# A change to a kernel

A Trainium2 kernel in raw Bass. Each change is traced through the code before it is run; then its result is given, and at the end why.

## The inputs

From the reference program:

~~~python
D_MODEL = 2048
BATCH = 1
SEQ = 256
DEPTH = 2
N_MIXERS = 2
N_HEADS = 16
HEAD_DIM = D_MODEL // N_HEADS
Q_BLOCK = 128
CONV_WIDTH = 3
D_FF = 4 * D_MODEL
N_MOD = 6
RMS_EPS = 1e-6
FORGET_BIAS_CENTER = 3.0
kernel_name = 'fox_shortconv_hybrid_adaln'
_drawn_inputs = setup_inputs
def setup_inputs(seed: int = 0) -> dict:
    key = jax.random.key(seed)
    ks = jax.random.split(key, 16)
    D = D_MODEL
    n_fox = (DEPTH + 1) // 2
    n_conv = DEPTH // 2
    nrm = lambda k, shape, fan_in, mult=1.0: jax.random.normal(k, shape, jnp.float32) * (mult * fan_in ** -0.5)
    return {
        'x': jax.random.normal(ks[0], (BATCH, SEQ, D), jnp.float32),
        'c': jax.random.normal(ks[1], (BATCH, D), jnp.float32),
        'ada_w': nrm(ks[2], (DEPTH, D, N_MOD * D), D, 0.5),
        'ada_b': 0.01 * jax.random.normal(ks[3], (DEPTH, N_MOD * D), jnp.float32),
        'norm_mix': 1.0 + 0.02 * jax.random.normal(ks[4], (DEPTH, D), jnp.float32),
        'norm_mlp': 1.0 + 0.02 * jax.random.normal(ks[5], (DEPTH, D), jnp.float32),
        'fox_w_in': nrm(ks[6], (n_fox, D, 3 * D + N_HEADS), D),
        'fox_b_f': FORGET_BIAS_CENTER + 0.1 * jax.random.normal(ks[7], (n_fox, N_HEADS), jnp.float32),
        'fox_w_out': nrm(ks[8], (n_fox, D, D), D),
        'conv_w_in': nrm(ks[9], (n_conv, D, 3 * D), D),
        'conv_w': nrm(ks[10], (n_conv, CONV_WIDTH, D), CONV_WIDTH),
        'conv_w_out': nrm(ks[11], (n_conv, D, D), D),
        'mlp_w_up': nrm(ks[12], (DEPTH, D, D_FF), D),
        'mlp_w_down': nrm(ks[13], (DEPTH, D_FF, D), D_FF),
        'final_norm': 1.0 + 0.02 * jax.random.normal(ks[14], (D,), jnp.float32),
    }
def setup_inputs(seed=0):
    import zlib
    import numpy as np
    out = dict(_drawn_inputs(seed))
    spreads = {}
    factors = {'norm_mix': 4.547, 'norm_mlp': 4.27, 'fox_b_f': 64.0, 'final_norm': 7.657}
    for name, (base, spread) in spreads.items():
        noise = np.random.default_rng([zlib.crc32(name.encode()), seed]).standard_normal(out[name].shape)
        drawn = base * np.exp(spread * noise) if base else spread * noise
        out[name] = __import__('jax').numpy.asarray(drawn.astype(out[name].dtype))
    for name, factor in factors.items():
        out[name] = (out[name] * factor).astype(out[name].dtype)
    return out
~~~

## The kernel

This version passes the check below. Parts that the changes do not touch are left out, as marked.

~~~python
from contextlib import ExitStack
import concourse.bass as bass
from concourse import mybir
F32 = mybir.dt.float32
F32R = mybir.dt.float32r
ACT = mybir.ActivationFunctionType
ALU = mybir.AluOpType
AX = mybir.AxisListType
P = 128
D = 2048
T = 256
H = 16
DH = D // H
FF = 4 * D
# ... lines 15 to 18 left out
KC = D // P
TT = T // P
NU = 512
NB = NU // P
NG = D // NU
QK = 4
NQ = KC // QK
EK = 2
NE = KC // EK
WR = 4
SLICES = FF // D
# ... lines 30 to 33 left out
U_CONV = U_MLP0 + 2 * NG * SLICES
U_OUT1 = U_CONV + 3 * NG
U_MLP1 = U_OUT1 + NG
R_OUT0, R_MLP0, R_OUT1, R_MLP1 = 0, NG, NG * (1 + SLICES), NG * (2 + SLICES)
PARTS = [(0, 0), (0, 1), (0, 2), (0, 3), (0, 4), (0, 5), (1, 0), (1, 1), (1, 3), (1, 2), (1, 4), (1, 5)]
SH_MIX0, SC_MIX0, _, SH_MLP0, SC_MLP0, _, SH_MIX1, SC_MIX1, SH_MLP1, _, SC_MLP1, _ = range(12)
GATE = {(0, 2): 0, (0, 5): 1, (1, 2): 2, (1, 5): 3}
A_START = 2 * NG
# ... lines 42 to 44 left out
A_CONV = A_MLP0 + 4 * NG
A_MLP1 = A_CONV + 2 * NG
# ... lines 47 to 49 left out
DENSE = [2] * 8
LIGHT = [1] * 8
MOST = [2, 2, 2, 2, 2, 2, 1, 1]
HALF = [2, 1, 2, 1, 2, 1, 2, 1]
NONE = [0] * 8
def plan(counts):
    first, done, ends = [], 0, []
    for per_slot in counts:
        row = []
        for s in per_slot:
            row.append((done, done + s))
            done += s
            while len(ends) < done // KC:
                ends.append(len(first) * NE + len(row) - 1)
        first.append(row)
# ... lines 65 to 71 stand in the diff
    with ctx:
        def sb(name, shape, dt=F32):
            return ctx.enter_context(nc.sbuf_tensor(name, shape, dt))
        def sem(name):
            return ctx.enter_context(nc.semaphore(name))
        def over(tensors):
            with ExitStack() as shared:
                return [shared.enter_context(nc.sbuf_tensor(*t)) for t in tensors]
        start_ring, xnT, vrow, upto, wf, wf_hi, wf_lo = over([
# ... lines 81 to 89 stand in the diff
        vs = sb("vs", [P, TT, 2, NU], F32R)
        mid = sb("mid", [P, KC, 2, T], F32R)
        final_row, y = over([("final_row", [P, D], F32), ("y", [P, TT, D], F32)])
        h = sb("h", [P, KC, 2, T], F32R)
        nf_row, = over([("nf_row", [P, NB, T], F32R)])
        hb = sb("hb", [P, 2, EK, T])
# ... lines 96 to 99 left out
        xr = sb("xr", [P, TT, D])
        raw = sb("raw", [P, NQ, QK, NU])
        w_hi = sb("w_hi", [P, WR, EK, NU], F32R)
        w_lo = sb("w_lo", [P, WR, EK, NU], F32R)
        acc = sb("acc", [P, 2, NU])
        scratch = sb("scratch", [P, 2, TT, NU])
        flat = scratch[:, :, :, :].rearrange("p s a n -> p (s a n)")
        prob0 = flat[:, 0:NB * P].rearrange("p (j t) -> p j t", j=NB)
# ... lines 108 to 113 stand in the diff
        ones = sb("ones", [P, P])
        ones_r = sb("ones_r", [P, P], F32R)
        vcol = sb("vcol", [P, 4, VROWS])
        c_col = sb("c_col", [P, KC])
        ca = sb("ca", [P, KC])
        ce = sb("ce", [P, 2, KC])
# ... lines 120 to 126 left out
        row_sum = sb("row_sum", [P, TT, NB])
# ... lines 128 to 136 left out
        ps = ctx.enter_context(nc.psum_tensor("ps", [P, 8, NU], F32))
        SUM = 7
        MIX_GAIN = [vcol[:, 0, KC * (1 + l):KC * (2 + l)] for l in range(2)]
        MLP_GAIN = [vcol[:, 0, KC * (3 + l):KC * (4 + l)] for l in range(2)]
        ada_bias = vcol[:, 1:3, :].rearrange("p a n -> p (a n)")
        taps = vcol[:, 3, 0:3 * KC]
# ... lines 143 to 173 left out
        evacuated = [sem(f"evacuated{i}") for i in range(2)]
# ... lines 175 to 203 left out
        gated0 = sem("gated0")
        added0 = sem("added0")
        added = sem("added")
        relu = sem("relu")
        relu2 = sem("relu2")
# ... lines 209 to 215 stand in the diff
        conv_gated = sem("conv_gated")
        conv_hi = sem("conv_hi")
        conv_ready = sem("conv_ready")
        final_step = sem("final_step")
        y_ready = [sem(f"y_ready{i}") for i in range(TT)]
        y_ready_act = [sem(f"y_ready_act{i}") for i in range(TT)]
# ... lines 222 to 224 left out
        class Unit:
            def __init__(self, u, par, before):
                self.u, self.par, self.before = u, par, before
            def chan(self):
                return ps[:, 2 * self.par:2 * self.par + 2, :].rearrange("p b (j t) -> p (b j) t", t=T)
            def tok(self):
                return ps[:, 2 * self.par:2 * self.par + 2, :]
        def at(u):
            return Unit(u, u % 2, u // 2)
        def at_mlp(base, s, n):
            return Unit(base + 2 * NG * s + n, n % 2, base // 2 + NG * s + n // 2)
        def quarter(w, row0, q, col, width=NU):
            return w.rearrange("(k p) n -> p k n", p=P)[:, ds(row0 + QK * q, QK), ds(col, width)]
        def ada_quarter(i, q):
            b, n = ADA[i]
            layer, part = PARTS[b]
            return quarter(ada_w[layer], 0, q, D * part + NU * n)
        def cols(n):
            return slice(NU * n, NU * (n + 1))
# ... lines 244 to 255 stand in the diff
            sp.dma_start(vrow[0:KC, 0, :], c.rearrange("b (k p) -> (b k) p", p=P)).then_inc(c_arrived, 16)
            def unit(u, w, row0, col, qs_=range(NQ), first=False):
                for q in qs_:
                    if not first:
                        sp.wait_ge(split_ready, NE * (u - 1) + 2 * q + 2)
                    sp.dma_start(raw[:, q], quarter(w, row0, q, col)).then_inc(raw_arrived[q], 16)
# ... lines 262 to 270 left out
            def mlp(l, base):
                with sp.Fori(0, SLICES) as s:
                    for n in range(NG):
                        unit(base + 2 * NG * s + n, mlp_w_up[l], 0, D * s + NU * n)
                    for n in range(NG):
                        unit(base + 2 * NG * s + NG + n, mlp_w_down[l], KC * s, NU * n)
            for u in range(1, 3 * NG):
                unit(u, fox_w_in[0], 0, D * (u % 3) + NU * (u // 3))
            for n in range(NG):
                unit(U_OUT0 + n, fox_w_out[0], 0, NU * n)
            mlp(0, U_MLP0)
            for i in range(3 * NG):
                unit(U_CONV + i, conv_w_in[0], 0, D * (i % 3) + NU * (i // 3))
            for n in range(NG):
                unit(U_OUT1 + n, conv_w_out[0], 0, NU * n)
            mlp(1, U_MLP1)
            for a in range(TT):
                sp.wait_ge(y_ready[a], 1)
                sp.dma_start(out[0].rearrange("(a p) n -> p a n", p=P)[:, a, 0:D // 2],
                             y[:, a, 0:D // 2]).then_inc(out_written, 16)
            sp.wait_ge(out_written, 16 * 2 * TT)
        @block.gpsimd
        def _(pool):
            pool.memset(ident[:, :], 0.0).then_inc(const_ready, 1)
# ... lines 295 to 300 left out
            for m in (ident, ident_r):
# ... lines 302 to 308 left out
            for t in range(NQ * (A_END - A_START)):
# ... lines 310 to 312 left out
                else:
                    pool.wait_ge(ada_steps, QK * (t - 1))
# ... lines 315 to 319 left out
        def _(pe):
            mm = nc.tensor.matmul
            turn = nc.tensor.transpose
            def chan_pair(un, e, rhs):
                for kk in range(EK):
# ... lines 325 to 327 left out
                    for j in range(NB):
                        o = ps[:, 2 * un.par + j // 2, T * (j % 2):T * (j % 2 + 1)]
# ... lines 330 to 334 left out
            def tok_pair(un, e, lhs, blocks=range(TT)):
                for kk in range(EK):
                    k = EK * e + kk
                    hi, lo = w_hi[:, e % WR, kk, :], w_lo[:, e % WR, kk, :]
                    for a in blocks:
                        o = ps[:, 2 * un.par + a, :]
# ... lines 341 to 345 left out
            def pairs(un, src, multiply=chan_pair, ready=None, after=None, es=range(NE)):
                for e in es:
                    if e == 0 and not (isinstance(un.u, int) and un.u < 2):
                        pe.wait_ge(evacuated[un.par], un.before)
                    pe.wait_ge(split_ready, NE * un.u + e + 1)
                    if ready is not None:
                        ready(e)
                    multiply(un, e, src).then_inc(split_used, 1)
                    if after is not None and e in after:
                        after[e]()
            def by_block(un, src, ready=None, after=None):
                pairs(un, src, tok_pair, ready=ready, after=after, es=range(NE // 2))
                for e in range(NE // 2, NE):
                    pe.wait_ge(split_ready, NE * un.u + e + 1)
                    if ready is not None:
                        ready(e)
                    last = tok_pair(un, e, src, [0])
                last.then_inc(block0_done, 1)
                for e in range(NE // 2, NE):
                    tok_pair(un, e, src, [1]).then_inc(split_used, 1)
# ... lines 366 to 375 left out
            def sums(table, first, n, is_gate, extra=None):
                hooks = {}
                for e in range(NE):
                    calls = []
                    if NE * n + e in table:
                        i = table[NE * n + e]
                        calls.append(lambda i=i: ada_sum(first + i, i % 2, is_gate(i)))
                    if extra is not None and e in extra:
                        calls.append(extra[e])
                    if calls:
                        hooks[e] = lambda calls=calls: [f() for f in calls]
                return hooks
            pe.wait_ge(const_ready, 11)
            pe.wait_ge(c_arrived, 16)
            turn(ps[:, 4, 0:KC], vrow[0:KC, 0, :], ident[0:KC, 0:KC]).then_inc(c_turned, 1)
# ... lines 391 to 423 left out
            def h_chunks(i):
                return lambda e: pe.wait_ge(h_ready, NE * i + e + 1)
# ... lines 426 to 460 left out
            def scores(g):
                pe.wait_ge(evacuated[(3 * g) % 2], (3 * g) // 2 + 1)
                pe.wait_ge(evacuated[(3 * g + 1) % 2], (3 * g + 1) // 2 + 1)
# ... lines 464 to 477 left out
            def turn_probs(g):
                pe.wait_ge(norm_p, 3 * g + 3)
                for j in range(NB):
                    o = ps[:, 4 + j // 2, T * (j % 2):T * (j % 2 + 1)]
                    turn(o[:, 0:P], prob0[:, j, :], ident[:, :])
                    turn(o[:, P:T], prob1[:, j, 0:P], ident[:, :])
                    last = turn(ps[:, 6, P * j:P * (j + 1)], prob1[:, j, P:T], ident[:, :])
                last.then_inc(turned, 1)
            def mix_values(g):
                u = 3 * g + 2
                pe.wait_ge(pt_ready, 2 * g + 2)
                pe.wait_ge(evacuated[u % 2], u // 2 + 1)
# ... lines 490 to 499 left out
            for u in range(1, 3 * NG):
                g, t = u // 3, u % 3
                if t == 0:
                    extra = {2: lambda: mix_values(g - 1)}
                elif t == 1:
                    extra = None if g else {0: forget_logits, 4: forget_turn, 6: forget_sums}
                else:
                    extra = {1 if g else 2: lambda: scores(g), 7: lambda: turn_probs(g)}
                pairs(at(u), h, tok_pair if t == 2 else chan_pair, after=sums(QKV_SUM, A_START, u, qkv_gate, extra))
            def mid_chunks(sem_, n):
                return lambda e: e % 2 or pe.wait_ge(sem_, n + e // 2 + 1)
            for n in range(NG):
                hooks = sums(QKV_SUM, A_START, U_OUT0 + n, qkv_gate, None if n else {2: lambda: mix_values(NG - 1)})
                if n == NG - 1:
                    by_block(at(U_OUT0 + n), mid, after=hooks)
                else:
                    pairs(at(U_OUT0 + n), mid, tok_pair, ready=None if n else mid_chunks(attn_ready, 0), after=hooks)
            def turn_pair(i, e, blocks=range(TT)):
                for a in blocks:
                    pe.wait_ge((scaled0, scaled1)[a], NQ * (i - 1) + e // 2 + 1)
                    for j in range(EK):
                        last = turn(ps[:, 4 + 2 * (e % 2) + j, P * a:P * (a + 1)],
                                    scratch[:, (e // 2) % 2, a, P * (EK * (e % 2) + j):P * (EK * (e % 2) + j + 1)], ident[:, :])
                if 1 in blocks:
                    last.then_inc(h_turned, 1)
            def norm(i):
                pe.wait_ge(mod_ready, (0, A_MLP0, A_CONV, A_MLP1)[i])
# ... lines 527 to 530 left out
            def next_pair(i):
                return {e: (lambda e=e: turn_pair(i, e + 2)) for e in range(NE - 2)}
            def turn_hidden(n, hid):
                pe.wait_ge(relu2, hid + 1)
                pe.wait_ge(hid_ready, hid)
                for j in range(NB):
                    for a in range(TT):
                        last = turn(ps[:, 4 + j // 2, T * (j % 2) + P * a:T * (j % 2) + P * (a + 1)],
                                    scratch[:, n % 2, a, P * j:P * (j + 1)], ident[:, :])
                last.then_inc(hid_turned, 1)
            def mlp_slice(base, s, l, first_ada=None, is_gate=False, norm_i=None):
                for n in range(2 * NG):
                    un = at_mlp(base, s, n)
                    extra = next_pair(norm_i) if norm_i is not None and n == 0 else None
                    if 0 < n <= NG:
                        extra = {2: lambda: turn_hidden(n - 1, NG * SLICES * l + NG * s + n - 1)}
                    hooks = extra if first_ada is None else sums(SLICE_SUM, first_ada, n, lambda i: is_gate, extra)
                    if n < NG:
                        pairs(un, h, tok_pair, ready=h_chunks(norm_i) if norm_i is not None and n == 0 else None, after=hooks)
                        continue
                    ready = mid_chunks(hid_ready, NG * SLICES * l + NG * s) if n == NG else None
                    if n == 2 * NG - 1:
                        by_block(un, mid, after=hooks)
                    else:
                        pairs(un, mid, tok_pair, ready=ready, after=hooks)
            norm(1)
            mlp_slice(U_MLP0, 0, 0, A_MLP0, True, norm_i=1)
            with pe.Fori(1, SLICES - 1) as s:
# ... lines 559 to 569 stand in the diff
                    pairs(at(U_OUT1 + n), mid, tok_pair, ready=None if n else mid_chunks(conv_ready, 0), after=hooks)
            norm(3)
            mlp_slice(U_MLP1, 0, 1, A_MLP1, True, norm_i=3)
            with pe.Fori(1, SLICES - 1) as s:
                mlp_slice(U_MLP1, s, 1)
            mlp_slice(U_MLP1, SLICES - 1, 1)
        @block.scalar
        def _(act):
            op = nc.scalar.activation
            def split(u, i):
# ... lines 580 to 583 left out
                op(w_hi[:, e % WR], raw[:, e // 2, EK * (e % 2):EK * (e % 2 + 1)], ACT.Copy).then_inc(hi_ready, 1)
            def split_first(e):
# ... lines 586 to 589 left out
                op(w_hi[:, e % WR], raw[:, e // 2, EK * (e % 2):EK * (e % 2 + 1)], ACT.Copy).then_inc(hi_ready, 1)
            def body(un, first=None, after=None, last=False):
                for i in range(NE):
# ... lines 593 to 596 left out
                    if after is not None and i in after:
                        after[i]()
# ... lines 599 to 613 left out
            act.dma_start(wf[:, :, :], fox_w_in[0].rearrange("(k p) n -> p k n", p=P)[:, :, 3 * D:3 * D + H]).then_inc(wf_arrived, 16)
            act.wait_ge(c_step, 1)
            op(ce[:, 0, :], c_col[:, :], ACT.Exp, scale=-1.0).then_inc(c_exp, 1)
            def square(i, n, a):
                count = i * TT * NG + TT * n + a
                if count:
                    act.wait_ge(squared, count)
# ... lines 621 to 633 left out
            def scale_x(m):
# ... lines 635 to 637 left out
                for a in range(TT):
                    op(scratch[:, m % 2, a, :], xr[:, a, cols(m)], ACT.Copy, scale=inv[:, a:a + 1]).then_inc(x_scaled, 1)
            def copy_x(m):
                act.wait_ge(x_turned, m + 1)
                op(xnT[:, NB * m:NB * (m + 1), :],
                   ps[:, 2 + 2 * (m % 2):4 + 2 * (m % 2), :].rearrange("p b (j t) -> p (b j) t", t=T),
                   ACT.Copy).then_inc(x_copied, 1)
# ... lines 645 to 653 left out
            op(wf_hi[:, :, :], wf[:, :, :], ACT.Copy).then_inc(wf_split, 1)
            def high(i, e):
                act.wait_ge(mod_even, NE * i + e + 1)
                op(h[:, EK * e:EK * (e + 1), 0, :], hb[:, e % 2, :, :], ACT.Copy).then_inc(h_hi, 1)
            def start_pair(e):
# ... lines 659 to 665 left out
                for j in range(EK):
                    k = EK * e + j
                    last = op(hb[:, e % 2, j, :], xnT[:, k, :], ACT.Identity, scale=gain[:, k:k + 1],
# ... lines 669 to 677 left out
            def forget_half():
                act.wait_ge(f_done, 1)
                op(f_half, ps[0:H, 4, T:2 * T], ACT.Copy).then_inc(f_act, 1)
# ... lines 681 to 685 left out
            def forget_rows():
                act.wait_ge(f_done, 3)
                op(nf_hi[:, :], ps[0:H, 6, 0:T], ACT.Copy, scale=-1.0).then_inc(f_act, 1)
# ... lines 689 to 700 left out
            def exps(g):
                act.wait_ge(max_step, 4 * g + 4)
                for j in range(NB):
                    for b in range(TT):
                        src = ps[:, 6, P * j:P * (j + 1)] if b == 0 else ps[:, 4 + j // 2, T * (j % 2):T * (j % 2 + 1)]
                        op(prob0[:, j, :] if b == 0 else prob1[:, j, :], src, ACT.Exp, bias=exp_bias[:, b, j:j + 1],
                           accum_out=row_sum[:, b, j:j + 1]).then_inc(exp_done, 1)
            def round_probs(g):
                act.wait_ge(turned, g + 1)
                op(pa_hi, ps[:, 4:6, :].rearrange("p b (j t) -> p (b j) t", t=T), ACT.Copy).then_inc(pt_hi_ready, 1)
                op(pb_hi, ps[:, 6, :].rearrange("p (j t) -> p j t", t=P), ACT.Copy).then_inc(pt_hi_ready, 1)
            def round_attn(g):
                act.wait_ge(pv_done, g + 1)
                op(mid[:, NB * g:NB * (g + 1), 0, :], ps[:, 4:6, :].rearrange("p b (j t) -> p (b j) t", t=T),
                   ACT.Copy).then_inc(attn_hi, 1)
            def round_qkv(u):
# ... lines 717 to 719 left out
                if t == 2:
                    op(vs[:, :, 0, :], un.tok(), ACT.Copy).then_inc(qkv_hi, 1)
                else:
                    act.wait_ge(pv_done, g)
                    op((qs, ks)[t][:, :, 0, :], un.chan(), ACT.Copy, scale=SCALE if t == 0 else 1.0).then_inc(qkv_hi, 1)
            for u in range(3 * NG):
                g, t = u // 3, u % 3
                after = {}
                if u == 0:
                    pass
                elif t == 0:
                    after = {0: lambda: round_probs(g - 1), 1: lambda: load_nf(g), 3: lambda: round_attn(g - 1)}
                elif t == 1 and g == 0:
                    after = {1: forget_half, 2: forget_log, 7: forget_rows}
                elif t == 2:
                    after = {4: lambda: exps(g)}
# ... lines 736 to 748 left out
            def residual(un, n, r0, norm_i=None, after=None, last=False):
                hooks = dict(after or {})
                if norm_i is not None and n:
                    hooks[2] = lambda: [square_after(norm_i, r0, n - 1, a) for a in range(TT)]
                if n < NG - 1:
                    body(un, None, hooks)
                    return
                for i in range(WR):
                    split(un.u, i)
                    if i in hooks:
                        hooks[i]()
                if norm_i is not None:
                    act.wait_ge(added0, r0 // NG + 1)
                    square(norm_i, n, 0)
                if not last:
                    split(un.u, 4)
                if norm_i is not None:
                    take_root(norm_i, 0)
                if norm_i is not None and not last:
                    scale0(norm_i, 0)
                    scale0(norm_i, 1)
                if not last:
                    split(un.u, 5)
                if norm_i is not None:
                    act.wait_ge(added, r0 + NG)
                    square(norm_i, n, 1)
                    take_root(norm_i, 1)
                if last:
                    return
                split(un.u, 6)
                if norm_i is not None:
                    norm_pair(norm_i, 0)
                split(un.u, 7)
                if norm_i is not None:
                    norm_pair(norm_i, 1)
                    scale0(norm_i, 2)
                    norm_pair(norm_i, 2)
            def scale0(i, m):
# ... lines 787 to 789 left out
                op(scratch[:, m % 2, 0, :], xr[:, 0, cols(m)], ACT.Copy, scale=inv[:, 0:1]).then_inc(scaled0, 1)
            def norm_pair(i, e):
# ... lines 792 to 799 left out
                op(hb[:, e % 2, 0, :], ps[:, 4 + 2 * (e % 2), 0:T], ACT.Identity, scale=gain[:, k:k + 1],
# ... lines 801 to 806 left out
            def load_gate(layer, part, n_added):
                act.wait_ge(added, n_added)
                act.dma_start(gate[:, :], ada_b[layer:layer + 1, D * part:D * (part + 1)].broadcast_to([P, D])
                              ).then_inc(gate_arrived, 16)
            def first_gate():
                round_attn(NG - 1)
                act.dma_start(gate[:, :], ada_b[0:1, 2 * D:3 * D].broadcast_to([P, D])).then_inc(gate_arrived, 16)
            for n in range(NG):
                residual(at(U_OUT0 + n), n, R_OUT0, 1,
                         None if n else {0: lambda: round_probs(NG - 1), 3: first_gate})
            def hidden(un, n, hid, n_added):
                half = scratch[:, n % 2, :, :]
# ... lines 819 to 822 left out
                op(half, un.tok(), ACT.Relu).then_inc(evacuated[un.par], 1)
                act.wait_ge(evacuated[un.par], un.before + 1)
                op(half, half, ACT.Square).then_inc(relu2, 1)
            def round_hidden(n, hid):
                act.wait_ge(hid_turned, hid + 1)
                op(mid[:, NB * n:NB * (n + 1), 0, :], ps[:, 4:6, :].rearrange("p b (j t) -> p (b j) t", t=T),
                   ACT.Copy).then_inc(hid_hi, 1)
            def mlp_slice(base, s, l, norm_before=None, gate_part=None, norm_after=None, last=False):
                hid = SLICES * NG * l + NG * s
                r0 = (R_MLP0, R_MLP1)[l] + NG * s
                for n in range(NG):
                    un = at_mlp(base, s, n)
                    hooks = {7: lambda: hidden(un, n, hid + n, r0)}
                    if n == 0 and norm_before is not None:
                        hooks.update(rest_of_norm(norm_before))
                        hooks[5] = lambda: load_gate(l, gate_part, r0)
                    if n:
                        hooks[3] = lambda: round_hidden(n - 1, hid + n - 1)
                    body(un, None, hooks)
                for n in range(NG):
# ... lines 843 to 847 left out
                    residual(at_mlp(base, s, NG + n), n, r0, norm_after, final, last=last and n == NG - 1)
            def load_final():
                act.dma_start(final_row[:, :], final_norm.rearrange("(o n) -> o n", o=1).broadcast_to([P, D])
                              ).then_inc(final_arrived, 16)
            mlp_slice(U_MLP0, 0, 0, norm_before=1, gate_part=5)
            with act.Fori(1, SLICES - 1) as s:
                mlp_slice(U_MLP0, s, 0)
            mlp_slice(U_MLP0, SLICES - 1, 0, norm_after=2)
            def conv_copy(i):
# ... lines 857 to 869 stand in the diff
                op(mid[:, NB * g:NB * (g + 1), 0, :], conv_y, ACT.Copy).then_inc(conv_hi, 1)
            for i in range(3 * NG):
                g, t = i // 3, i % 3
                hooks = {}
                if i == 0:
# ... lines 875 to 885 stand in the diff
            mlp_slice(U_MLP1, SLICES - 1, 1, norm_after=4, last=True)
            for a in range(TT):
                act.wait_ge(inv_ready, TT * 4 + a + 1)
                act.wait_ge(final_step, NG - 1 + a + 1)
                op(y[:, a, D // 2:D], y[:, a, D // 2:D], ACT.Copy, scale=inv[:, a:a + 1]).then_inc(y_ready_act[a], 1)
                act.wait_ge(y_ready_act[a], 1)
                act.dma_start(out[0].rearrange("(a p) n -> p a n", p=P)[:, a, D // 2:D], y[:, a, D // 2:D]).then_inc(out_written, 16)
        @block.vector
        def _(dve):
# ... lines 895 to 902 left out
            def ada_step(k, slot, src, col, steps, count):
                if k == 0:
                    v.tensor_scalar(acc[:, slot, :], src, ca[:, col:col + 1], None, ALU.mult).then_inc(steps, 1)
                else:
                    dve.wait_ge(steps, count)
                    v.scalar_tensor_tensor(acc[:, slot, :], src, ca[:, col:col + 1], acc[:, slot, :],
                                           ALU.mult, ALU.add).then_inc(steps, 1)
            def ada(i0, steps):
                for step in range(*steps):
# ... lines 912 to 914 left out
                    q = k // QK
                    if k % QK == 0:
                        dve.wait_ge(ada_arrived[q % 2], 16 * (2 * (i0 + i - A_START) + q // 2 + 1))
                    ada_step(k, i % 2, ada_raw[:, q % 2, k % QK, :], k, ada_steps, KC * (i0 + i - A_START) + k)
            def store_columns(i, col, bank, summed):
                dve.wait_ge(*summed)
                v.tensor_tensor(mod[:, ds(col, NB)], ps[:, bank, 0:NB], bias_of(col), ALU.add).then_inc(mod_ready, 1)
            def bias_of(col):
                return ada_bias[:, ds(col, NB)]
            def ada_store(i, col):
                store_columns(i, col, SUM, (ada_summed, i - A_START + 1))
            def gate_store(i, n, n_gate):
                dve.wait_ge(ada_summed, i - A_START + 1)
                dve.wait_ge(gate_arrived, 16 * n_gate)
                v.tensor_tensor(gate[:, cols(n)], ps[:, SUM, :], gate[:, cols(n)], ALU.add).then_inc(mod_ready, 1)
            def body(un, first=None, after=None, steps=None, i0=0, last=False):
                for i in range(NE):
# ... lines 932 to 935 left out
                    if after is not None and i in after:
                        after[i]()
# ... lines 938 to 946 left out
            def inverse_rms(a, calls):
# ... lines 948 to 950 left out
                if n == 1:
                    stat(v.scalar_tensor_tensor(root2[:, a], root[:, a], ms[:, a], root[:, a], ALU.mult, ALU.mult))
                else:
                    stat(v.tensor_tensor(root2[:, a], root[:, a], root[:, a], ALU.mult))
                    stat(v.tensor_tensor(root2[:, a], root2[:, a], ms[:, a], ALU.mult))
                stat(v.tensor_scalar(root2[:, a], root2[:, a], -0.5, 1.5, ALU.mult, ALU.add))
                v.tensor_tensor(inv[:, a], root[:, a], root2[:, a], ALU.mult).then_inc(inv_ready, n)
# ... lines 958 to 960 left out
            v.tensor_scalar(ce[:, 1, :], ce[:, 0, :], 1.0, None, ALU.add).then_inc(c_step, 1)
# ... lines 962 to 964 left out
            v.tensor_tensor(ca[:, :], c_col[:, :], ce[:, 0, :], ALU.mult).then_inc(c_step, 1)
            dve.wait_ge(c_step, 4)
            def start_tile(i, q):
# ... lines 968 to 971 left out
                for j in range(START_DVE):
                    ada_step(START_DVE * q + j, i % 2, start_ring[:, t % RING, j, :], QK * q + j, start_steps,
# ... lines 974 to 977 left out
            def gain_of(i, n, scale, gains):
                c0 = slice(NB * n, NB * (n + 1)) if n is not None else slice(0, KC)
                v.scalar_tensor_tensor(gain[:, c0], mod[:, KC * scale + c0.start:KC * scale + c0.stop], 1.0, gains[:, c0],
                                       ALU.add, ALU.mult).then_inc(gain_ready, 1)
# ... lines 982 to 989 left out
            def start_stats():
                dve.wait_ge(squared, TT * NG)
                stat(v.tensor_reduce(ss_part[:, :], ss[:, :, :], AX.X, ALU.add))
# ... lines 993 to 1016 left out
            def forget_logits():
                dve.wait_ge(f_act, 1)
                v.scalar_tensor_tensor(f_z, ps[0:H, 4, 0:T], bf[:, 0:1], f_half, ALU.add, ALU.add).then_inc(f_step, 1)
                dve.wait_ge(f_step, 1)
                v.scalar_tensor_tensor(f_e, f_z, -1.0, f_z, ALU.mult, ALU.min).then_inc(f_step, 1)
# ... lines 1022 to 1027 left out
            def forget_rows():
                dve.wait_ge(f_act, 4)
                v.scalar_tensor_tensor(nf_lo[:, :], ps[0:H, 6, 0:T], -1.0, nf_hi[:, :].bitcast(F32),
                                       ALU.mult, ALU.subtract).then_inc(f_rows, 1)
                v.tensor_copy(f_tok[:, :, :], ps[:, 6, T:T + TT * H].rearrange("p (a h) -> p a h", a=TT)).then_inc(f_rows, 1)
            def maxima(g):
# ... lines 1034 to 1041 left out
                v.tensor_tensor(row_max[:, :, :], row_max[:, :, :], f_g, ALU.add).then_inc(max_step, 1)
                dve.wait_ge(max_step, 4 * g + 3)
                v.tensor_tensor(exp_bias[:, :, :], f_g, row_max[:, :, :], ALU.subtract).then_inc(max_step, 1)
            def normalise(g):
                dve.wait_ge(exp_done, 8 * g + 8)
                v.reciprocal(row_inv[:, :, :], row_sum[:, :, :]).then_inc(norm_p, 1)
                dve.wait_ge(norm_p, 3 * g + 1)
                for b, pr in enumerate((prob0, prob1)):
                    n = P * (b + 1)
                    v.tensor_tensor(pr, pr, row_inv[:, b, :].rearrange("p (j o) -> p j o", o=1).broadcast_to([P, NB, n]),
                                    ALU.mult).then_inc(norm_p, 1)
# ... lines 1053 to 1062 left out
            def low_qkv(u):
# ... lines 1064 to 1066 left out
                if t == 2:
                    v.tensor_tensor(vs[:, :, 1, :], un.tok(), vs[:, :, 0, :].bitcast(F32),
                                    ALU.subtract).then_inc(evacuated[un.par], 1)
                    return
                dst = (qs, ks)[t]
                v.scalar_tensor_tensor(dst[:, :, 1, :], un.chan(), SCALE if t == 0 else 1.0, dst[:, :, 0, :].bitcast(F32),
                                       ALU.mult, ALU.subtract).then_inc(evacuated[un.par], 1)
            def stores(table, n, store, extra=None):
                hooks = dict(extra or {})
# ... lines 1076 to 1093 left out
            for u in range(3 * NG):
                g, t = u // 3, u % 3
                extra = {}
# ... lines 1097 to 1102 left out
                if t == 0:
                    extra = {0: lambda: low_probs(g - 1), 3: lambda: low_attn(g - 1)}
                elif t == 1 and g == 0:
                    extra = {1: forget_logits, 3: forget_log, 5: forget_copy, 7: forget_rows}
                elif t == 2:
                    extra = {3: lambda: maxima(g), 5: lambda: normalise(g)}
# ... lines 1109 to 1115 left out
            def add_gated(un, n, r):
# ... lines 1117 to 1119 left out
                v.tensor_tensor(tmp, un.tok(), gate[:, cols(n)].rearrange("p (o n) -> p o n", o=1).broadcast_to([P, TT, NU]),
                                ALU.mult).then_inc(evacuated[un.par], 1)
                dve.wait_ge(evacuated[un.par], un.before + 1)
                v.tensor_tensor(xr[:, :, cols(n)], xr[:, :, cols(n)], tmp, ALU.add).then_inc(added, 1)
            def add_block(un, n, a, closed):
                tmp = scratch[:, n % 2, a, :]
                mult = v.tensor_tensor(tmp, ps[:, 2 * un.par + a, :], gate[:, cols(n)], ALU.mult)
                if a == 0:
                    mult.then_inc(gated0, 1)
                    dve.wait_ge(gated0, closed + 1)
                else:
                    mult.then_inc(evacuated[un.par], 1)
                    dve.wait_ge(evacuated[un.par], un.before + 1)
                v.tensor_tensor(xr[:, a, cols(n)], xr[:, a, cols(n)], tmp, ALU.add).then_inc(added0 if a == 0 else added, 1)
            def stats_early(i):
                dve.wait_ge(squared, TT * NG * i + TT * (NG - 1))
                stat(v.tensor_reduce(ss_part[:, :], ss[:, :, 0:NG - 1], AX.X, ALU.add))
                v.tensor_scalar(ss_part[:, :], ss_part[:, :], D * EPS, None, ALU.add).then_inc(stat_step, 1)
# ... lines 1138 to 1143 left out
            def scale1(i, m):
# ... lines 1145 to 1147 left out
                v.tensor_scalar(scratch[:, m % 2, 1, :], xr[:, 1, cols(m)], inv[:, 1:2], None, ALU.mult).then_inc(scaled1, 1)
            def norm_pair(i, e):
# ... lines 1150 to 1155 left out
                v.tensor_scalar(hb[:, e % 2, 1, :], ps[:, 5 + 2 * (e % 2), 0:T], gain[:, k:k + 1],
                                mod[:, KC * shift + k:KC * shift + k + 1], ALU.mult, ALU.add).then_inc(mod_odd, 1)
# ... lines 1158 to 1161 left out
            def norm_gain(i):
                scale, gains, stored = ((0, None, 0), (SC_MLP0, MLP_GAIN[0], A_START + 2 * NG),
                                        (SC_MIX1, MIX_GAIN[1], A_MLP0 + 3 * NG), (SC_MLP1, MLP_GAIN[1], A_MLP1))[i]
                dve.wait_ge(mod_ready, stored)
                gain_of(i, None, scale, gains)
            def output(n):
                dve.wait_ge(final_arrived, 16)
                dve.wait_ge(added, R_MLP1 + NG * (SLICES - 1) + n + 1)
                v.tensor_tensor(y[:, :, cols(n)], xr[:, :, cols(n)],
                                final_row[:, cols(n)].rearrange("p (o n) -> p o n", o=1).broadcast_to([P, TT, NU]),
                                ALU.mult).then_inc(final_step, 1)
            def output_block(n, a):
                dve.wait_ge(*((added0, R_MLP1 // NG + SLICES), (added, R_MLP1 + NG * SLICES))[a])
                v.tensor_tensor(y[:, a, cols(n)], xr[:, a, cols(n)], final_row[:, cols(n)], ALU.mult).then_inc(final_step, 1)
            def output_scale(a):
                dve.wait_ge(inv_ready, TT * 4 + a + 1)
                v.tensor_scalar(y[:, a, 0:D // 2], y[:, a, 0:D // 2], inv[:, a:a + 1], None, ALU.mult).then_inc(y_ready[a], 1)
            def residual(un, n, r, norm_i=None, after=None, steps=None, i0=0, last=False):
                hooks = dict(after or {})
                if n < NG - 1:
                    body(un, {7: lambda: add_gated(un, n, r)}, hooks, steps, i0)
                    return
                for i in range(WR):
                    split(un.u, i)
                    if i in hooks:
                        hooks[i]()
# ... lines 1188 to 1225 left out
            for n in range(NG):
                u = U_OUT0 + n
                extra = None if n else {0: lambda: low_probs(NG - 1), 3: lambda: low_attn(NG - 1)}
                residual(at(u), n, R_OUT0, 1, stores(QKV_STORE, u, qkv_store, extra), PLAN_QKV[0][u], A_START)
# ... lines 1230 to 1234 left out
            def mlp_slice(base, s, l, i0=None, store=None, norm_before=None, norm_after=None, last=False):
                hid = SLICES * NG * l + NG * s
                r = (R_MLP0, R_MLP1)[l] + NG * s
                for n in range(2 * NG):
                    un = at_mlp(base, s, n)
                    extra = {}
                    if n == 0 and norm_before is not None:
                        extra = rest_of_norm(norm_before)
                    if 0 < n <= NG:
                        extra[3] = lambda: low_hidden(n - 1, hid + n - 1)
                    if last and n > NG:
                        extra[1] = lambda: output(n - NG - 1)
                    hooks = extra if store is None else stores(SLICE_STORE, n, store, extra)
                    steps = None if store is None else PLAN_SLICE[0][n]
                    if n < NG:
                        body(un, None, hooks, steps, i0)
                    else:
                        residual(un, n - NG, r, norm_after, hooks, steps, i0, last=last and n == 2 * NG - 1)
# ... lines 1253 to 1256 left out
                closed_of = lambda r: R_MLP0 // NG + s
                mlp_slice(U_MLP0, s, 0, A_MLP0 + NG * s,
                          lambda n: ada_store(A_MLP0 + NG * s + n, KC * SH_MIX1 + KC * (s - 1) + NB * n))
            mlp_slice(U_MLP0, SLICES - 1, 0, A_MLP0 + NG * (SLICES - 1),
                      lambda n: ada_store(A_MLP0 + NG * (SLICES - 1) + n, KC * SH_MLP1 + NB * n), norm_after=2)
# ... lines 1262 to 1298 stand in the diff
                closed_of = lambda r: R_MLP1 // NG + s
                mlp_slice(U_MLP1, s, 1)
            mlp_slice(U_MLP1, SLICES - 1, 1, norm_after=4, last=True)
_INS = ['x', 'c', 'ada_w', 'ada_b', 'norm_mix', 'norm_mlp', 'fox_w_in', 'fox_b_f', 'fox_w_out', 'conv_w_in',
        'conv_w', 'conv_w_out', 'mlp_w_up', 'mlp_w_down', 'final_norm']
def kernel(**inputs):
# ... lines 1305 to 1314 left out
    args.append(nc.dram_tensor("out_dram", (1, T, D), F32, kind="ExternalOutput").ap())
# ... lines 1316 to 1318 left out
~~~

## The check

Each version is built for the chip and then run in the instruction-level simulator with its race detector on. The run must end, and the outputs must be finite and agree with the reference within bounds. A version can fail by a data race, a semaphore race, a deadlock, NaN or inf, wrong values, a read of memory that it has not written, or a refusal by the build. The simulator fills memory that was never written with NaN and refuses most reads of bytes that still belong to an earlier tile.

## Change 1, to the kernel above

~~~diff
--- before.py
+++ after.py
@@ -65,7 +65,7 @@
     return first, ends
 PLAN_QKV = plan([NONE] + [DENSE, LIGHT] + [DENSE, DENSE, LIGHT] * 3 + [MOST, MOST, MOST, [2, 2, 2, 0, 0, 0, 0, 0]])
 PLAN_SLICE = plan([NONE, HALF, HALF, HALF, HALF, LIGHT, LIGHT, NONE])
-PLAN_CONV = plan([NONE, DENSE, [1] * 7 + [0]] + [HALF, DENSE, [1] * 7 + [0]] * 3)
+PLAN_CONV = plan([NONE, DENSE, [1] * 7 + [0]] + [MOST, MOST, [1] * 7 + [0]] * 3)
 def build(nc, x, c, ada_w, ada_b, norm_mix, norm_mlp, fox_w_in, fox_b_f, fox_w_out,
           conv_w_in, conv_w, conv_w_out, mlp_w_up, mlp_w_down, final_norm, out):
     ctx = ExitStack()
@@ -81,9 +81,9 @@
             ("start_ring", [P, RING, QK, NU], F32), ("xnT", [P, KC, T], F32), ("vrow", [VROWS, 4, P], F32),
             ("upto", [P, TT, T], F32), ("wf", [P, KC, H], F32), ("wf_hi", [P, KC, H], F32R), ("wf_lo", [P, KC, H], F32R)])
         _, nf_hi, nf_lo = over([("at_mid8", [P, RING, QK, NU], F32), ("nf_hi", [H, T], F32R), ("nf_lo", [H, T], F32R)])
-        _, conv_b, conv_c, conv_u, _, gate = over([
-            ("at_qs", [P, 2, QK, NU], F32), ("conv_b", [P, NB, T], F32), ("conv_c", [P, NB, T], F32),
-            ("conv_u", [P, NB, T + 2], F32), ("to_vs", [P, 1016], F32), ("gate", [P, D], F32)])
+        _, conv_b, conv_c, _, gate = over([
+            ("at_qs", [P, 2, QK, NU], F32), ("conv_b", [P, NB, T], F32), ("conv_c", [P, TT, NU], F32),
+            ("to_vs", [P, QK, NU], F32), ("gate", [P, D], F32)])
         ada_raw = sb("ada_raw", [P, 2, QK, NU])
         qs = sb("qs", [P, NB, 2, T], F32R)
         ks = sb("ks", [P, NB, 2, T], F32R)
@@ -108,6 +108,7 @@
         prob1 = flat[:, NB * P:NB * P * 3].rearrange("p (j t) -> p j t", j=NB)
         f_half, f_z, f_e, f_log = [flat[0:H, T * i:T * (i + 1)] for i in range(4)]
         conv_y = flat[:, 0:NB * T].rearrange("p (j t) -> p j t", j=NB)
+        conv_rows = scratch[:, 1, :, :]
         ident = sb("ident", [P, P])
         ident_r = sb("ident_r", [P, P], F32R)
         causal = sb("causal", [P, P], F32R)
@@ -209,7 +210,9 @@
         hid_turned = sem("hid_turned")
         hid_hi = sem("hid_hi")
         hid_ready = sem("hid_ready")
-        conv_zero = sem("conv_zero")
+        conv_gate = sem("conv_gate")
+        conv_turned = sem("conv_turned")
+        conv_gate_ready = sem("conv_gate_ready")
         conv_in = sem("conv_in")
         conv_tap = sem("conv_tap")
         conv_step = sem("conv_step")
@@ -244,12 +247,12 @@
         def sums_of(plan_, overrides={}):
             at_sum, at_store = {}, {}
             for i, end in enumerate(plan_[1]):
-                s, t = overrides.get(i, (end + 4, end + 5))
+                s, t = overrides.get(i, (end + 2, end + 3))
                 at_sum[s] = i
                 at_store[t] = i
             return at_sum, at_store
         QKV_SUM, QKV_STORE = sums_of(PLAN_QKV, {2 * NG: (8 * 3 * NG + 5, 8 * 3 * NG + 6), 3 * NG - 1: (123, 123)})
-        SLICE_SUM, SLICE_STORE = sums_of(PLAN_SLICE, {NG - 1: (58, 59)})
+        SLICE_SUM, SLICE_STORE = sums_of(PLAN_SLICE)
         CONV_SUM, CONV_STORE = sums_of(PLAN_CONV)
         @block.sync
         def _(sp):
@@ -559,11 +562,28 @@
                 mlp_slice(U_MLP0, s, 0, A_MLP0 + NG * s)
             mlp_slice(U_MLP0, SLICES - 1, 0, A_MLP0 + NG * (SLICES - 1))
             norm(2)
+            def turn_conv(count):
+                if count % 2 == 0:
+                    pe.wait_ge(conv_gate, count // 2 + 1)
+                else:
+                    pe.wait_ge(conv_in, count // 2 + 1)
+                for j in range(NB):
+                    for a in range(TT):
+                        last = turn(ps[:, 4 + j // 2, T * (j % 2) + P * a:T * (j % 2) + P * (a + 1)],
+                                    conv_rows[:, a, P * j:P * (j + 1)], ident[:, :])
+                last.then_inc(conv_turned, 1)
             for i in range(3 * NG):
-                pairs(at(U_CONV + i), h, ready=None if i else h_chunks(2),
-                      after=sums(CONV_SUM, A_CONV, i, lambda i: i < NG, None if i else next_pair(2)))
+                g, t = i // 3, i % 3
+                extra = next_pair(2) if i == 0 else None
+                if i and t == 0:
+                    extra = {1: lambda: turn_conv(2 * g - 1)}
+                elif t == 1:
+                    extra = {1: lambda: turn_conv(2 * g)}
+                pairs(at(U_CONV + i), h, tok_pair, ready=None if i else h_chunks(2),
+                      after=sums(CONV_SUM, A_CONV, i, lambda i: i < NG, extra))
             for n in range(NG):
-                hooks = sums(CONV_SUM, A_CONV, 3 * NG + n, lambda i: i < NG)
+                hooks = sums(CONV_SUM, A_CONV, 3 * NG + n, lambda i: i < NG,
+                             None if n else {1: lambda: turn_conv(2 * NG - 1)})
                 if n == NG - 1:
                     by_block(at(U_OUT1 + n), mid, after=hooks)
                 else:
@@ -857,13 +877,23 @@
                 un = at(U_CONV + i)
                 g, t = i // 3, i % 3
                 done(un)
-                act.wait_ge(conv_ready, g)
-                op((conv_b, conv_c)[t][:, :, :], un.chan(), ACT.Copy).then_inc(evacuated[un.par], 1)
-            def conv_first_tap(g):
-                act.wait_ge(conv_in, g + 1)
+                if t == 0:
+                    act.wait_ge(conv_turned, 2 * g)
+                    op(conv_rows, un.tok(), ACT.Copy).then_inc(conv_gate, 1)
+                else:
+                    act.wait_ge(conv_in, g)
+                    op(conv_c[:, :, :], un.tok(), ACT.Copy).then_inc(evacuated[un.par], 1)
+            def conv_copy_gate(g):
+                act.wait_ge(conv_turned, 2 * g + 1)
+                act.wait_ge(conv_gated, g)
+                op(conv_b[:, :, :], ps[:, 4:6, :].rearrange("p b (j t) -> p (b j) t", t=T), ACT.Copy
+                   ).then_inc(conv_gate_ready, 1)
+            def conv_last_tap(g):
+                act.wait_ge(conv_turned, 2 * g + 2)
                 act.wait_ge(conv_ready, g)
                 for j in range(NB):
-                    last = op(conv_y[:, j, :], conv_u[:, j, 0:T], ACT.Copy, scale=taps[:, NB * g + j:NB * g + j + 1])
+                    col = 2 * KC + NB * g + j
+                    last = op(conv_y[:, j, :], ps[:, 4 + j // 2, T * (j % 2):T * (j % 2 + 1)], ACT.Copy, scale=taps[:, col:col + 1])
                 last.then_inc(conv_tap, 1)
             def conv_round(g):
                 act.wait_ge(conv_gated, g + 1)
@@ -875,11 +905,15 @@
                     hooks = rest_of_norm(2)
                     hooks[5] = lambda: load_gate(1, 2, R_OUT1)
                 elif t == 0:
-                    hooks[1] = lambda: conv_round(g - 1)
-                hooks[7] = (lambda: conv_copy(i)) if t < 2 else (lambda: conv_first_tap(g))
+                    hooks = {2: lambda: conv_last_tap(g - 1), 4: lambda: conv_round(g - 1)}
+                elif t == 1:
+                    hooks[2] = lambda: conv_copy_gate(g)
+                if t < 2:
+                    hooks[7] = lambda: conv_copy(i)
                 body(at(U_CONV + i), None, hooks)
             for n in range(NG):
-                residual(at(U_OUT1 + n), n, R_OUT1, 3, None if n else {1: lambda: conv_round(NG - 1)})
+                residual(at(U_OUT1 + n), n, R_OUT1, 3,
+                         None if n else {2: lambda: conv_last_tap(NG - 1), 4: lambda: conv_round(NG - 1)})
             mlp_slice(U_MLP1, 0, 1, norm_before=3, gate_part=5)
             with act.Fori(1, SLICES - 1) as s:
                 mlp_slice(U_MLP1, s, 1)
@@ -1262,37 +1296,37 @@
             def conv_input(g):
                 un = at(U_CONV + 3 * g + 2)
                 done(un)
-                dve.wait_ge(conv_zero, 1)
+                dve.wait_ge(conv_turned, 2 * g + 1)
                 dve.wait_ge(evacuated[1 - un.par], at(U_CONV + 3 * g + 1).before + 1)
-                v.tensor_tensor(conv_u[:, :, 2:T + 2], conv_c[:, :, :], un.chan(), ALU.mult).then_inc(evacuated[un.par], 1)
-                dve.wait_ge(evacuated[un.par], un.before + 1)
-                v.memset(row_sum[:, :, :], 0.0).then_inc(conv_in, 1)
+                v.tensor_tensor(conv_rows, conv_c[:, :, :], un.tok(), ALU.mult).then_inc(conv_in, 1)
             def conv_taps(g):
                 dve.wait_ge(conv_tap, g + 1)
-                for tap in (1, 2):
+                for tap in (1, 0):
+                    back = 2 - tap
                     for j in range(NB):
                         col = KC * tap + NB * g + j
-                        v.scalar_tensor_tensor(conv_y[:, j, :], conv_u[:, j, tap:tap + T], taps[:, col:col + 1],
-                                               conv_y[:, j, :], ALU.mult, ALU.add).then_inc(conv_step, 1)
-                    dve.wait_ge(conv_step, 2 * NB * g + NB * tap)
+                        v.scalar_tensor_tensor(conv_y[:, j, back:T], ps[:, 4 + j // 2, T * (j % 2):T * (j % 2 + 1) - back],
+                                               taps[:, col:col + 1], conv_y[:, j, back:T],
+                                               ALU.mult, ALU.add).then_inc(conv_step, 1)
+                    dve.wait_ge(conv_step, 2 * NB * g + NB * (2 - tap))
+                dve.wait_ge(conv_gate_ready, g + 1)
                 v.tensor_tensor(conv_y, conv_b[:, :, :], conv_y, ALU.mult).then_inc(conv_gated, 1)
             def conv_low(g):
                 dve.wait_ge(conv_hi, g + 1)
                 v.tensor_tensor(mid[:, NB * g:NB * (g + 1), 1, :], conv_y, mid[:, NB * g:NB * (g + 1), 0, :].bitcast(F32),
                                 ALU.subtract).then_inc(conv_ready, 1)
-            v.memset(conv_u[:, :, 0:2], 0.0).then_inc(conv_zero, 1)
             for i in range(3 * NG):
                 g, t = i // 3, i % 3
                 extra = {}
                 if i == 0:
                     extra = rest_of_norm(2)
                 elif t == 0:
-                    extra = {0: lambda: conv_taps(g - 1), 2: lambda: conv_low(g - 1)}
+                    extra = {2: lambda: conv_taps(g - 1), 4: lambda: conv_low(g - 1)}
                 elif t == 2:
                     extra = {7: lambda: conv_input(g)}
                 body(at(U_CONV + i), None, stores(CONV_STORE, i, conv_store, extra), PLAN_CONV[0][i], A_CONV)
             for n in range(NG):
-                extra = None if n else {0: lambda: conv_taps(NG - 1), 2: lambda: conv_low(NG - 1)}
+                extra = None if n else {2: lambda: conv_taps(NG - 1), 4: lambda: conv_low(NG - 1)}
                 residual(at(U_OUT1 + n), n, R_OUT1, 3, stores(CONV_STORE, 3 * NG + n, conv_store, extra))
             mlp_slice(U_MLP1, 0, 1, A_MLP1, gate_of(1, A_MLP1), norm_before=3)
             with dve.Fori(1, SLICES - 1) as s:
~~~

### Trace

1. Hunks in order.
- PLAN_CONV: units 3, 6, 9 go from HALF to MOST and units 4, 7, 10 from DENSE to MOST.
- Overlay: `conv_u` goes, `conv_c` becomes [P, TT, NU], `to_vs` becomes [P, QK, NU].
- `conv_rows = scratch[:, 1, :, :]` is added.
- Semaphores: `conv_zero` goes; `conv_gate`, `conv_turned`, `conv_gate_ready` come.
- `sums_of`: default (end+4, end+5) becomes (end+2, end+3); the SLICE override goes.
- PE: `turn_conv` into banks 4 and 5; conv units use `tok_pair`.
- Scalar: `conv_copy` split by t; `conv_copy_gate` and `conv_last_tap` added; hooks moved.
- Vector: `conv_input` writes `conv_rows`; the taps read PSUM with shifts; the memset goes; hooks moved.

2. Does the plan still total 8 items? Unit 1 gives 16, unit 2 gives 7, and three groups of 14+14+7 = 35 give 105. The total is 128 = 8 x KC, and A_MLP1 - A_CONV = 2*NG = 8. Ends are 15, 28, 37, 50, 59, 73, 82, 94. Sums fall at 17, 30, 39, 52, 61, 75, 84, 96, and stores one later. Slots 96 and 97 are e = 0 and 1 of OUT1 unit 0, which takes hooks. This closes.

3. Slice sums: HALF is 12 per unit and LIGHT 8, so ends are 18, 28, 39, 55. Item 3 now sums at 57 and stores at 58. Unit 7 covers slots 56 to 63; `by_block` passes `after` for e 0 to 3, and Vector `residual` runs hooks for i in 0 to 3. Both 57 (e=1) and 58 (i=2) are reached. The body of `ada_sum` is left out. Since the store follows its sum by one slot in every plan and both follow the last step's slot, no cycle shows there.

4. QKV, checked the same way: ends are 15, 27, 35, 47, 55, 63, 75, 83, 95, 104, 113, and the two overrides stay. A middle case is end 63: sum at 65 (unit 8, e=1), before `scores(2)` in the same hook list; store at 66 (i=2), before `maxima` at 3. No cycle appears.

5. Overlay bytes: `conv_c` stays at 2*512*4 = 4096. Old `conv_u` plus `to_vs` was 4*258*4 + 1016*4 = 8192; the new `to_vs` is 4*512*4 = 8192. `gate` keeps its offset. `conv_y` is flat 0 to 1023, which is scratch slot 0, so `conv_rows` in slot 1 is disjoint.

6. Can `conv_rows` be overwritten while norm 2 still uses slot 1? `turn_pair(2, 7)` is the PE hook after e=5 of unit 48, and `conv_copy(0)` comes at ACT hook 7 after `done(un)`. The body of `done` is left out; taken as the wait for the unit's matmuls, it places the copy behind those transposes, since the Trainium skill's TensorE page says matmuls complete in program order.

7. Do banks 4 and 5 clash between norm 2 and `turn_conv(0)`? Norm pair 6 reads 4 and 5; PE waits `h_ready` for every pair of unit 48 before reaching unit 49's e=1. That wait comes before the transposes.

8. Legality: `turn_conv` takes F32 rows and F32 `ident`, as `turn_hidden` does. Each tap has one PSUM tensor and one SBUF tensor; each output slice of `turn_conv` lies inside one bank. Tap 1 uses back = 1 (rows 1 to T-1 from 0 to T-2), and tap 0 uses back = 2. That is a causal convolution with implicit zero start, so the removed memset is not needed.

9. Removed increments. The old lines ended in `.then_inc(evacuated[un.par], 1)` for t=0 and t=1 (ACT) and for t=2 (Vector). The new lines are:
- t=0: `op(conv_rows, un.tok(), ACT.Copy).then_inc(conv_gate, 1)`
- t=1: `.then_inc(evacuated[un.par], 1)`
- t=2: `v.tensor_tensor(conv_rows, conv_c[:, :, :], un.tok(), ALU.mult).then_inc(conv_in, 1)`
So only one unit in three still increments `evacuated`. Does anything else supply it?

10. `turn_conv` ends in `last.then_inc(conv_turned, 1)`. `conv_copy_gate` increments `conv_gate_ready`, `conv_last_tap` `conv_tap`, and the taps `conv_step` and `conv_gated`. None touches `evacuated`. The shared `body` functions have left-out lines, but `hidden`, `add_gated`, `low_qkv` and the old conv code each do their own increment, one per unit, and the waits of `un.before + 1` in `hidden`, `add_gated` and the old conv code fit exactly one. An additional one inside `body` would break those counts.

11. The waits are unchanged: `pe.wait_ge(evacuated[un.par], un.before)` at e == 0 of every unit from 2 on. Numbers: U_OUT0 = 12, U_MLP0 = 16, U_CONV = 16 + 2*4*4 = 48. Units 0, 2, ..., 46 give `evacuated[0]` = 24, and units 1, 3, ..., 47 give `evacuated[1]` = 24.
- Unit 48: par 0, before 24: passes.
- Unit 49: par 1, before 24: passes.
- Unit 50: par 0, before 25: needs unit 48's increment, which is gone.

12. Could `evacuated[0]` still reach 25? ACT's unit 49 copy raises `evacuated[1]` to 25, the other parity. The next conv increment of `evacuated[0]` is unit 52's copy (t=1, par 0), whose `done` needs PE to finish unit 52, behind unit 50. So PE stops at e=0 of unit 50. The data order itself is sound (`conv_gate` precedes `turn_conv(0)`, which precedes unit 50 on PE), but the old wait was not removed with its increment.

13. Effects: ACT and Vector can split only up to WR = 4 pairs of unit 50 while `split_used` stands still. `conv_input(0)` needs unit 50 done. SP waits on `split_ready`. No engine can advance.

14. Remaining places: in `conv_input`, the wait for unit 49, `at(...).before + 1` = 25 on `evacuated[1]`, would pass for g=0. For g=1 the wait on unit 52 needs `evacuated[0]` >= 27, again above what is supplied. Same fault.

15. Weighing: sums, overlay, taps and scratch slots close on the printed lines. The missing `evacuated[0]` increment stops PE at unit 50 on every schedule, before any conv value reaches the output. No race or wrong value found comes earlier. The forecast is a hang.

Verdict before the run: it deadlocks (chance of passing: 4 in 100).

### Result

The version deadlocked.

~~~text
DeadlockException: Deadlock detected!
simulate(): machine quiescent with 8 timeline(s) still parked — deadlock:
  Core 0: ACT waits for PE, PE waits for ACT.
  The program has branches, so an instruction said to be still to come may never run.
  Core 0: ACT is stuck at I-13826 (Activation, kernel.py:604): split_used (Sem139) is 400 and must be >= 401. PE I-7780 (Matmult, kernel.py:347) would add 1, but comes 12 instructions after I-7768, where PE is stuck; 303 more instructions would add to it.
  Core 0: PE is stuck at I-7768 (EventSemaphore, just before kernel.py:345): evacuated0 (Sem140) is 24 and must be >= 25. ACT I-13900 (Activation, kernel.py:885) would add 1, but comes 46 instructions after I-13826, where ACT is stuck; 15 more instructions would add to it.
  Core 0: PL is stuck at I-1275 (DMACopy, kernel.py:318): ada_steps (Sem133) is 464 and must be >= 468. DVE I-17804 (TensorScalarPtr, kernel.py:939) would add 1, but comes 2 instructions after I-17801, where DVE is stuck; 175 more instructions would add to it.
  Core 0: DVE is stuck at I-17801 (TensorTensor, kernel.py:933): hi_ready (Sem137) is 404 and must be >= 405. ACT I-13826 (Activation, kernel.py:604) would add 1, but ACT is stuck at it; 299 more instructions would add to it.
  Core 0: SP is stuck at I-595 (DMACopy, kernel.py:264): split_ready (Sem138) is 404 and must be >= 406. DVE I-17801 (TensorTensor, kernel.py:933) would add 1, but DVE is stuck at it; 299 more instructions would add to it.
~~~

## Trying a fix

Steps 9 to 12 found this fault: PE is stuck before kernel.py:345 with `evacuated0` at 24, needing 25, unit 50's wait for unit 48. ACT's `split_used` (400, needs 401) and the DVE, SP and PL lines follow from it. Step 14 names the same slip for later units.

~~~diff
--- before.py
+++ after.py
@@ -211,5 +211,4 @@
         hid_hi = sem("hid_hi")
         hid_ready = sem("hid_ready")
-        conv_gate = sem("conv_gate")
         conv_turned = sem("conv_turned")
         conv_gate_ready = sem("conv_gate_ready")
@@ -564,8 +563,6 @@
             norm(2)
             def turn_conv(count):
-                if count % 2 == 0:
-                    pe.wait_ge(conv_gate, count // 2 + 1)
-                else:
-                    pe.wait_ge(conv_in, count // 2 + 1)
+                source = at(U_CONV + 3 * (count // 2) + 2 * (count % 2))
+                pe.wait_ge(evacuated[source.par], source.before + 1)
                 for j in range(NB):
                     for a in range(TT):
@@ -880,7 +877,7 @@
                 if t == 0:
                     act.wait_ge(conv_turned, 2 * g)
-                    op(conv_rows, un.tok(), ACT.Copy).then_inc(conv_gate, 1)
-                else:
-                    act.wait_ge(conv_in, g)
+                    op(conv_rows, un.tok(), ACT.Copy).then_inc(evacuated[un.par], 1)
+                else:
+                    act.wait_ge(evacuated[un.par], un.before)
                     op(conv_c[:, :, :], un.tok(), ACT.Copy).then_inc(evacuated[un.par], 1)
             def conv_copy_gate(g):
@@ -1299,5 +1296,5 @@
                 dve.wait_ge(conv_turned, 2 * g + 1)
                 dve.wait_ge(evacuated[1 - un.par], at(U_CONV + 3 * g + 1).before + 1)
-                v.tensor_tensor(conv_rows, conv_c[:, :, :], un.tok(), ALU.mult).then_inc(conv_in, 1)
+                v.tensor_tensor(conv_rows, conv_c[:, :, :], un.tok(), ALU.mult).then_inc(evacuated[un.par], 1)
             def conv_taps(g):
                 dve.wait_ge(conv_tap, g + 1)
~~~

Each conv unit again raises `evacuated` once: unit 48 gives 25 and unit 50 gives 26 on parity 0, the values that `turn_conv(0)` and `turn_conv(1)` now await. The next increment of a parity always follows the counted one through PE. Remaining risks are bank 4 and 5 reuse, which rests on engine order, and slot 76, where a store meets `conv_low(2)` at hook 4; the left-out lines of `stores` likely join both. Chance of passing: 82 in 100.

The patched version passed the check.

The run confirms the rerouted `evacuated` increments; the patched version was not run on a chip. The patch cures the fault and keeps all of what the change set out to do. `conv_in` stays declared, though no printed line uses it any more. The forecast guessed at the left-out lines of `stores` for slot 76; the pass fits that guess without printing them. No run tested a single hunk alone.

## Why change 1 failed

The rule comes from the code: each unit must raise its parity's `evacuated` once, because `pairs` runs `pe.wait_ge(evacuated[un.par], un.before)` at e == 0 of each unit from 2 on. Before the change, `conv_copy` and `conv_input` supplied that increment. A chip would hang too, since PE's wait cannot be met; the Trainium skill's page on debugging hangs lists unsatisfiable semaphore waits as a cause.

The trace in hindsight. Steps 9 to 13 decided it, and they hold. Two statements are false, both harmless. Step 3's "the store follows its sum by one slot in every plan" fails for the QKV override (123, 123), where both share a slot. Step 4's "ends are 15, 27, 35, 47, 55, 63, 75, 83, 95, 104, 113" leaves out the twelfth end, 122, which an override replaces.

Steps 6 and 10 rested on left-out lines (`done`, the rest of `body`); the first run settles step 10's doubt, since no hidden increment raised `evacuated0` past 24. Step 14's further wait, `evacuated[0]` at 27 for g=1, is met in the patched version: units 48, 50 and 52 bring it to 27. The pass also covers the overlay, tap and plan edits of steps 2 to 8, for the simulator alone.

To carry over. When a change redirects a unit's completion increment to another semaphore, list every remaining wait on the old one and recount it per parity: here the bank-reuse wait in `pairs` still counted one increment from every unit.
